# A change to a kernel

A Trainium2 kernel in raw Bass. Each change is traced through the code before it is run; then its result is given, and at the end why.

## The inputs

From the reference program:

~~~python
D_MODEL = 1024
BATCH = 1
SEQ = 1024
DEPTH = 1
GRID_W = 64
CTX_LEN = 256
D_RNN = D_MODEL
LRU_BLOCKS = 8
LRU_BLOCK_W = D_RNN // LRU_BLOCKS
LRU_CONV_W = 4
LRU_CONV_LEFT = 2
LRU_C = 8.0
NA_HEADS = 16
HEAD_DIM = 64
D_ATT = NA_HEADS * HEAD_DIM
NA_ROWS = 8
NA_COLS = 16
ROPE_BASE = 10000.0
D_FF = ((8 * D_MODEL // 3 + 127) // 128) * 128
FFN_CONV_W = 3
FFN_CONV_LEFT = 1
N_MOD = 6
EPS = 1e-6
NEG_INF = -1e30
IN_SPLITS = (D_RNN, D_RNN + D_ATT, D_RNN + 2 * D_ATT, 2 * D_RNN + 2 * D_ATT, 2 * D_RNN + 3 * D_ATT, 2 * D_RNN + 3 * D_ATT + D_MODEL)
IN_COLS = 2 * D_RNN + 3 * D_ATT + 2 * D_MODEL
CTX_KV_COLS = D_RNN + 2 * D_ATT
kernel_name = 'hybrid_rglru_natten_dit_block'
_drawn_inputs = setup_inputs
def setup_inputs(seed: int = 0) -> dict:
    key = jax.random.key(seed)
    ks = jax.random.split(key, 32)
    L = DEPTH
    def nrm(k, shape, scale):
        return jax.random.normal(k, shape, jnp.float32) * scale
    a0 = jax.random.uniform(ks[15], (L, 2, D_RNN), jnp.float32, 0.9, 0.999)
    return {
        'x': nrm(ks[0], (BATCH, SEQ, D_MODEL), 1.0),
        'c': nrm(ks[1], (BATCH, D_MODEL), 1.0),
        'ctx': nrm(ks[2], (BATCH, CTX_LEN, D_MODEL), 1.0),
        'c_ctx': nrm(ks[3], (D_MODEL,), 1.0),
        'w_mod': nrm(ks[4], (L, D_MODEL, N_MOD * D_MODEL), 0.5 * D_MODEL ** -0.5),
        'b_mod': nrm(ks[5], (L, N_MOD * D_MODEL), 0.02),
        'norm_mix_g': 1.0 + nrm(ks[6], (L, D_MODEL), 0.02),
        'norm_ffn_g': 1.0 + nrm(ks[7], (L, D_MODEL), 0.02),
        'w_in': nrm(ks[8], (L, D_MODEL, IN_COLS), D_MODEL ** -0.5),
        'lru_conv_w': nrm(ks[9], (L, LRU_CONV_W, D_RNN), LRU_CONV_W ** -0.5),
        'lru_conv_b': nrm(ks[10], (L, D_RNN), 0.02),
        'lru_wa': nrm(ks[11], (L, 2, LRU_BLOCKS, LRU_BLOCK_W, LRU_BLOCK_W), LRU_BLOCK_W ** -0.5),
        'lru_ba': nrm(ks[12], (L, 2, D_RNN), 0.02),
        'lru_wx': nrm(ks[13], (L, 2, LRU_BLOCKS, LRU_BLOCK_W, LRU_BLOCK_W), LRU_BLOCK_W ** -0.5),
        'lru_bx': nrm(ks[14], (L, 2, D_RNN), 0.02),
        'lru_lambda': jnp.log(a0) - jnp.log1p(-a0),
        'q_norm_g': 1.0 + nrm(ks[16], (L, HEAD_DIM), 0.02),
        'k_norm_g': 1.0 + nrm(ks[17], (L, HEAD_DIM), 0.02),
        'na_rpb': nrm(ks[18], (L, NA_HEADS, 2 * NA_ROWS - 1, 2 * NA_COLS - 1), 0.1),
        'w_rnn_out': nrm(ks[19], (L, D_RNN, D_MODEL), D_RNN ** -0.5),
        'w_na_out': nrm(ks[20], (L, D_ATT, D_MODEL), D_ATT ** -0.5),
        'w_out': nrm(ks[21], (L, D_MODEL, D_MODEL), D_MODEL ** -0.5),
        'w_up': nrm(ks[22], (L, D_MODEL, 2 * D_FF), D_MODEL ** -0.5),
        'ffn_conv_w': nrm(ks[23], (L, FFN_CONV_W, 2 * D_FF), FFN_CONV_W ** -0.5),
        'ffn_conv_b': nrm(ks[24], (L, 2 * D_FF), 0.02),
        'w_down': nrm(ks[25], (L, D_FF, D_MODEL), D_FF ** -0.5),
    }
def setup_inputs(seed=0):
    import zlib
    import numpy as np
    out = dict(_drawn_inputs(seed))
    spreads = {}
    factors = {'ctx': 4.167,
     'norm_mix_g': 8.0,
     'norm_ffn_g': 8.0,
     'lru_conv_b': 5.432,
     'lru_ba': 8.0,
     'lru_bx': 8.0,
     'q_norm_g': 8.0,
     'k_norm_g': 8.0,
     'na_rpb': 39.143,
     'ffn_conv_b': 8.0}
    for name, (base, spread) in spreads.items():
        noise = np.random.default_rng([zlib.crc32(name.encode()), seed]).standard_normal(out[name].shape)
        drawn = base * np.exp(spread * noise) if base else spread * noise
        out[name] = __import__('jax').numpy.asarray(drawn.astype(out[name].dtype))
    for name, factor in factors.items():
        out[name] = (out[name] * factor).astype(out[name].dtype)
    return out
~~~

## The kernel

This version passes the check below. Parts that the changes do not touch are left out, as marked.

~~~python
from contextlib import ExitStack
import numpy as np
import concourse.bass as bass
from concourse import mybir
F32 = mybir.dt.float32
F32R = mybir.dt.float32r
ALU = mybir.AluOpType
ACT = mybir.ActivationFunctionType
AX_X = mybir.AxisListType.X
P = 128
D = 1024
KC = D // P
T = 1024
C = 256
N = C + T
GW = 64
HD = 64
PAIRS = KC
NT = T // P
NCT = C // P
# ... lines 21 to 28 left out
HALF = 512
assert sum(GROUPS) == FC
KEY_ROW0 = [min(max(2 * t - WIN // 2, 0), 2 * NT - WIN) for t in range(NT)]
KEY_ROWS = [9 if 2 <= t <= 5 else 8 for t in range(NT)]
BIAS_ROW0 = [KEY_ROW0[t] - 2 * t + WIN - 1 for t in range(NT)]
BIAS_ROWS = 14
def three_passes(pe, out, w_hi, w_lo, x_hi, x_lo, chunks):
    last = None
# ... lines 37 to 39 left out
        last = pe.matmul(out, w_lo(k), x_hi(k), start=False, stop=(k == chunks - 1))
    return last
def build(nc, xT, ctxT, svec, w_mod, b_mod, gains, w_fm, w_qkv, lru_w, lru_p, qk_g, rpb,
          w_mix, w_ff, ffn_p, consts, outT, yr_d, yn_d, smr_d, smn_d, bias_d):
    with ExitStack() as top:
        def sem(name):
            return top.enter_context(nc.semaphore(name))
        def sbuf(stack, name, shape, dt=F32):
            return stack.enter_context(nc.sbuf_tensor(name, shape, dt))
        def psum(stack, name, shape):
            return stack.enter_context(nc.psum_tensor(name, shape, F32))
# ... lines 51 to 92 left out
        root = sem("a_root")
        scaled = sem("a_scaled")
        hi_done = sem("a_hi")
        dve_step = sem("a_dve_step")
        bias_set = [sem(f"a_bias_set{n}") for n in range(2)]
# ... lines 98 to 167 left out
                def then(ins):
                    steps[0] += 1
                    ins.then_inc(dve_step, 1)
                    dve.wait_ge(dve_step, steps[0])
# ... lines 172 to 221 left out
XR, Q0, Q1, Q2, G, MR, MN = range(7)
# ... lines 223 to 226 left out
Q_TILES = NT + NCT
ATT = 2 * NT
def mixer_block(nc, sem, sbuf, psum, w_fm, w_qkv, lru_w, qk_g, bias_d, consts,
                eps, lrup, decay, xnh, xnl, yr_d, yn_d, smr_d, smn_d):
    with ExitStack() as st:
# ... lines 232 to 236 left out
        bias = sbuf(st, "bias", [P, 2, BIAS_ROWS + 2, GW])
        cst = sbuf(st, "cst", [P, P + 3 * GW + 2 * NT * HD])
        gqk = sbuf(st, "gqk", [P, 2, HD])
# ... lines 240 to 242 left out
        lw = sbuf(st, "lw", [P, 4, P])
        lp = sbuf(st, "lp", [P, 15])
        stat = sbuf(st, "stat", [P, ATT, 7])
        ysc = sbuf(st, "ysc", [P, ATT, 2])
        ytmp = sbuf(st, "ytmp", [P, 2, HD])
        zero = sbuf(st, "zero", [P, 3])
        one = sbuf(st, "one", [P, 1])
        ytok = sbuf(st, "ytok", [P, 4, P])
# ... lines 251 to 256 left out
        with ExitStack() as rnn:
# ... lines 258 to 260 left out
            xc = sbuf(rnn, "xc", [P, N])
            h0 = sbuf(rnn, "h0", [P, N])
            gD = sbuf(rnn, "gD", [P, N])
            gR = sbuf(rnn, "gR", [P, N])
            gI = sbuf(rnn, "gI", [P, N])
            gA = sbuf(rnn, "gA", [P, N])
            gel = sbuf(rnn, "gel", [P, T])
        att = st.enter_context(ExitStack())
        qpS = sbuf(att, "qpS", [P, 2, T], F32R)
        qrS = sbuf(att, "qrS", [P, 2, T], F32R)
        kS = sbuf(att, "kS", [P, 2, T], F32R)
        kX = sbuf(att, "kX", [P, 2, T], F32R)
        kcS = sbuf(att, "kcS", [P, 2, C], F32R)
        kcX = sbuf(att, "kcX", [P, 2, C], F32R)
        vS = sbuf(att, "vS", [P, Q_TILES, 2, P], F32R)
        with ExitStack() as rot:
            qrot = sbuf(rot, "qrot", [P, T])
            krot = sbuf(rot, "krot", [P, T])
            swp = sbuf(rot, "swp", [P, T])
        probT = [[sbuf(att, f"probT{part}{n}", [P, 7, P], F32R) for n in range(2)] for part in "HL"]
        prob = [sbuf(att, f"prob{n}", [P, 13, GW]) for n in range(2)]
        f_ps = [psum(st, f"f_ps{b}", [P, HALF]) for b in range(2)]
        q_ps = [psum(st, f"q_ps{b}", [P, HALF]) for b in range(2)]
        t_ps = [psum(st, f"t_ps{b}", [P, HALF]) for b in range(2)]
        o_ps = [psum(st, f"o_ps{b}", [P, HALF]) for b in range(2)]
        tr_banks = t_ps + o_ps
        raw_in = [sem(f"b_raw_in{s}") for s in range(3)]
        w_hi = sem("b_w_hi")
        w_lo = sem("b_w_lo")
        f_full = sem("b_f_full")
# ... lines 291 to 300 left out
        dve_step = sem("b_dve_step")
        rms_root = sem("b_rms_root")
        yr_ready = sem("b_yr_ready")
        yr_out = sem("b_yr_out")
# ... lines 305 to 318 stand in the diff
        set_done = sem("b_set_done")
        qk_done = sem("b_qk_done")
        bound_done = sem("b_bound_done")
        exp_done = sem("b_exp_done")
        pt_full = sem("b_pt_full")
        pt_hi = sem("b_pt_hi")
        pt_lo = sem("b_pt_lo")
        pv_done = sem("b_pv_done")
        y_step = sem("b_y_step")
        y_done = sem("b_y_done")
        yt_full = sem("b_yt_full")
# ... lines 330 to 337 left out
            return (fh[:, s, :, :].rearrange("p k c -> p (k c)"), fl[:, s, :, :].rearrange("p k c -> p (k c)"))
        values = qkv[:, :, 2 * P:3 * P].rearrange("p t (h f) -> p t h f", f=HD)
        def raw_wait(eng, u, i):
# ... lines 341 to 347 stand in the diff
            def _(sp):
                sp.dma_start(cst[:, :], consts).then_inc(const_in, 16)
                sp.dma_start(gqk[:, :, :], bass.AP(tensor=qk_g.tensor, offset=0, ap=[[0, P], [HD, 2], [1, HD]]))\
                  .then_inc(const_in, 16)
                def load(u, i):
                    if u in (Q0, Q1, Q2):
                        src = w_qkv[bass.ds(i, 1), :, 1024 * (u - Q0):1024 * (u - Q0) + 1024]
                    else:
                        src = w_fm[bass.ds(i * 4 + (u - 3 if u else 0), 1), :, :]
# ... lines 357 to 362 left out
                def store(dst, i, half, src, done):
                    rows = dst[bass.ds(i, 1), :, :] if half is None else \
                        dst[bass.ds(i, 1), :, HALF * half:HALF * half + HALF]
                    sp.dma_start(rows.rearrange("a p t -> (a p) t"), src).then_inc(done, 16)
                def turn(i, first, last):
                    if not first:
                        sp.wait_ge(bound_done, i * ATT)
# ... lines 370 to 372 left out
                    if not first:
                        sp.wait_ge(f_full, i * F_USES)
# ... lines 375 to 409 left out
            def _(pool):
                pool.memset(ssq[:, :, :], 1.0).then_inc(set_done, 1)
                pool.memset(zero[:, :], 0.0).then_inc(set_done, 1)
                pool.memset(one[:, :], 1.0).then_inc(set_done, 1)
                pool.wait_ge(set_done, 3)
                pool.wait_ge(const_in, 32)
                def turn(i, first):
                    if not first:
                        pool.wait_ge(qk_done, i * ATT)
# ... lines 419 to 430 left out
                    pool.wait_ge(bias_done, i * 3 + 3)
                    copies = 0
                    for n, (src, t0, tiles) in enumerate(TR_JOBS):
# ... lines 434 to 451 stand in the diff
                def f_bank(i, j):
                    if j >= 2:
                        pe.wait_ge(f_free, i * F_USES + j - 1)
                    return f_ps[j % 2]
                def fm(i, j, u, slot, c0, c1):
                    bank = f_bank(i, j)
                    return three_passes(pe, bank[:, 0:c1 - c0], lambda k: fh[:, slot, k, :],
                                        lambda k: fl[:, slot, k, :], lambda k: xnh[:, k, c0:c1],
                                        lambda k: xnl[:, k, c0:c1], KC).then_inc(f_full, 1)
# ... lines 461 to 464 left out
                def q_tile(i, t):
                    c0 = C + P * t if t < NT else P * (t - NT)
                    w0 = 0 if t < NT else P
                    if t >= 2:
                        pe.wait_ge(q_free, i * Q_TILES + t - 1)
                    last = three_passes(pe, q_ps[t % 2][:, w0:384], lambda k: xnh[:, k, c0:c0 + P],
# ... lines 471 to 496 stand in the diff
                            src = (qkv[:, t, 0:P] if dst is qpS else qkv[:, NT + t, P:2 * P] if dst is kcS
                                   else (qrot if dst is qrS else krot)[:, P * t:P * t + P])
                            last = pe.transpose(tr_banks[n % 4][:, P * (t - t0):P * (t - t0) + P], src, ident)
                        last.then_inc(tr_full, 1)
                def scores(i, u):
                    t, h = u // 2, u % 2
                    a, b = (f_ps if u % 2 == 0 else q_ps)
                    if u >= 2:
                        pe.wait_ge(exp_done, i * ATT + u - 1)
                    r0 = KEY_ROW0[t]
                    inner = KEY_ROWS[t] == 9
# ... lines 508 to 511 left out
                    if inner:
                        for part, k in enumerate((kS, kX)):
                            rows = k[:, h, :].rearrange("p (r c) -> p r c", c=GW)[:, r0:r0 + 9:8, :]
                            pe.matmul(b[:, 0:P], q, rows, start=(part == 0), stop=(part == 1))
                    for part, k in enumerate((kcS, kcX)):
                        last = pe.matmul(b[:, P:P + C], qpS[:, h, P * t:P * t + P], k[:, h, :],
                                         start=(part == 0), stop=(part == 1))
                    last.then_inc(qk_done, 1)
                def prob_transposes(i, u):
                    p = prob[u % 2][:, :, :].rearrange("p r c -> p (r c)")
                    pe.wait_ge(exp_done, i * ATT + u + 1)
                    if u >= 1:
                        pe.wait_ge(pt_lo, i * (2 * ATT) + 2 * u - 1)
                    for b in range(4):
                        last = pe.transpose(t_ps[0][:, P * b:P * b + P], p[:, P * b:P * b + P], ident)
                    last.then_inc(pt_full, 1)
                    if u >= 1:
                        pe.wait_ge(pt_lo, i * (2 * ATT) + 2 * u)
# ... lines 530 to 535 left out
                def weighted_values(i, u):
                    t, h = u // 2, u % 2
                    out = o_ps[u % 2][:, 0:P]
                    pe.wait_ge(pt_lo, i * (2 * ATT) + 2 * u + 2)
                    if u == 0:
                        pe.wait_ge(v_lo, i + 1)
                    if u >= 2:
                        pe.wait_ge(y_done, i * ATT + u - 1)
# ... lines 544 to 553 left out
                    last.then_inc(pv_done, 1)
                def y_transposes(i, j):
                    pe.wait_ge(y_done, i * ATT + (8 * j + 8))
                    for b in range(4):
                        last = pe.transpose(o_ps[1][:, P * b:P * b + P], ytok[:, b, :], ident)
                    last.then_inc(yt_full, 1)
                def turn(i, first):
                    pe.wait_ge(w_lo, i * UNITS + XR + 1)
                    fm(i, 0, XR, 0, *SEGS[0])
                    if not first:
                        y_transposes(i - 1, 1)
# ... lines 565 to 598 stand in the diff
                            weighted_values(i, u - 1)
                    weighted_values(i, ATT - 1)
                    pe.wait_ge(exp_done, i * ATT + ATT)
# ... lines 602 to 607 left out
            def _(act):
                def split_hi(u, i):
                    raw_wait(act, u, i)
                    act.copy(hi_parts(u)[0], raw[:, RAW_SLOT[u], :]).then_inc(w_hi, 1)
                def f_evac(i, j, out, func, **kw):
                    act.wait_ge(f_full, i * F_USES + j + 1)
                    return act.activation(out, f_ps[j % 2][:, 0:out.shape[1]], func, **kw).then_inc(f_free, 1)
                def q_evac(i, t):
                    w0 = 0 if t < NT else P
                    act.wait_ge(q_full, i * Q_TILES + t + 1)
                    act.copy(qkv[:, t, w0:384], q_ps[t % 2][:, w0:384])
# ... lines 619 to 631 stand in the diff
                       .then_inc(decayed, 1)
                    act.activation(gR[:, :], gR[:, :], ACT.Tanh, scale=lp[:, 13 + d:14 + d])
                    act.wait_ge(decayed, 4 * i + 2 * d + 1)
                    act.activation(gD[:, :], gA[:, :], ACT.Square).then_inc(decayed, 1)
                def root(i, d):
                    act.wait_ge(one_minus, 2 * i + d + 1)
                    act.activation(gD[:, :], gD[:, :], ACT.Sqrt).then_inc(rooted, 1)
                def tr_high(i, jobs):
                    for n in jobs:
                        dst, t0, tiles = TR_JOBS[n]
                        if dst is kcS:
                            act.wait_ge(yr_ready, i + 1)
                        act.wait_ge(tr_full, i * len(TR_JOBS) + n + 1)
                        for h, rows in enumerate(HEAD_ROWS):
# ... lines 646 to 651 stand in the diff
                def soft(i, u):
                    b = (f_ps if u % 2 == 0 else q_ps)[1]
                    act.wait_ge(bound_done, i * ATT + u + 1)
                    rows = KEY_ROWS[u // 2]
                    act.activation(prob[u % 2][:, 0:rows, :], prob[u % 2][:, 0:rows, :], ACT.Exp,
                                   bias=stat[:, u, 4:5], accum_out=stat[:, u, 5:6])
                    act.activation(prob[u % 2][:, 9:13, :], b[:, P:P + C].rearrange("p (r c) -> p r c", c=GW),
                                   ACT.Exp, bias=stat[:, u, 4:5], accum_out=stat[:, u, 6:7])\
                       .then_inc(exp_done, 1)
                def probT_high(i, u):
                    act.wait_ge(pt_full, i * (2 * ATT) + 2 * u + 1)
                    if u >= 2:
                        act.wait_ge(pv_done, i * ATT + u - 1)
                    act.copy(probT[0][u % 2][:, 0:4, :], t_ps[0][:, :].rearrange("p (a b) -> p a b", b=P))\
                       .then_inc(pt_hi, 1)
                    act.wait_ge(pt_full, i * (2 * ATT) + 2 * u + 2)
                    if KEY_ROWS[u // 2] == 9:
                        act.copy(probT[0][u % 2][0:GW, 4, :], t_ps[1][0:GW, 0:P])
                    act.copy(probT[0][u % 2][:, 5:7, :], t_ps[1][:, P:3 * P].rearrange("p (a b) -> p a b", b=P))\
                       .then_inc(pt_hi, 1)
                def y_evac(i, j):
                    act.wait_ge(yt_full, i * 2 + (j + 1))
                    if not (isinstance(i, int) and i == 0 and j == 0):
                        act.wait_ge(yt_out, i * 32 + j * 16)
                    act.copy(yT[:, :], o_ps[1][:, :]).then_inc(yt_ready, 1)
                def branch_gate(i, first, j):
                    if j or not first:
                        act.wait_ge(stage_out, i * 64 + j * 16)
                    f_evac(i, 17 + j, stage[:, :], ACT.Sigmoid)
                act.wait_ge(set_done, 3)
                split_hi(XR, 0)
                def turn(i, first, last):
                    if not first:
                        act.wait_ge(qk_done, i * ATT)
                    for u in (Q0, Q1, Q2):
                        split_hi(u, i)
                    f_evac(i, 0, pad[:, 2:2 + C], ACT.Copy)
                    if not first:
# ... lines 690 to 726 stand in the diff
                    for u in range(ATT):
                        probT_high(i, u)
                        if u + 2 < ATT:
# ... lines 730 to 738 left out
            def _(dve):
                def split_lo(u, i):
                    raw_wait(dve, u, i)
                    dve.wait_ge(w_hi, i * UNITS + u + 1)
                    hi, lo = hi_parts(u)
                    dve.tensor_tensor(lo, raw[:, RAW_SLOT[u], :], hi.bitcast(F32), ALU.subtract).then_inc(w_lo, 1)
                steps = [0]
                def then(ins):
                    steps[0] += 1
                    ins.then_inc(dve_step, 1)
                    dve.wait_ge(dve_step, base[0] + steps[0])
                base = [0]
# ... lines 751 to 769 left out
                def head_squares(i, t):
                    g0 = 0 if t < NT else 2
                    dve.wait_ge(q_free, i * Q_TILES + t + 1)
                    dve.tensor_reduce(ssq[:, t, g0:4], sqs[:, t % 2, HD * g0:256].rearrange("p (g f) -> p g f", f=HD),
                                      AX_X, ALU.add).then_inc(sq_used, 1)
                def gated_input(i, d):
                    dve.wait_ge(f_free, i * F_USES + 9 + 6 * d)
                    then(dve.tensor_tensor(gI[:, :], gI[:, :], xc[:, :], ALU.mult))
                def complement(i, d):
                    dve.wait_ge(decayed, 4 * i + 2 * d + 2)
                    dve.scalar_tensor_tensor(gD[:, :], gD[:, :], 1.0, gR[:, :], ALU.add, ALU.mult)\
                       .then_inc(one_minus, 1)
                def scan(i, d):
                    dve.wait_ge(rooted, 2 * i + d + 1)
                    then(dve.tensor_tensor(gI[:, :], gI[:, :], gD[:, :], ALU.mult))
                    if d == 0:
                        dve.tensor_tensor_scan(h0[:, :], gA[:, :], gI[:, :], 0.0, ALU.mult, ALU.add)\
                           .then_inc(gates_free, 1)
                    else:
                        then(dve.tensor_tensor_scan(gI[:, C - 1::-1], gA[:, C - 1::-1], gI[:, C - 1::-1], 0.0,
                                                    ALU.mult, ALU.add))
                        then(dve.tensor_tensor_scan(gI[:, N - 1:C - 1:-1], gA[:, N - 1:C - 1:-1],
                                                    gI[:, N - 1:C - 1:-1], gI[:, 0:1], ALU.mult, ALU.add))
                        last = dve.tensor_tensor(h0[:, C:N], h0[:, C:N], gI[:, C:N], ALU.add)
                        then(last)
                def rnn_out(i):
                    dve.wait_ge(f_free, i * F_USES + 17)
                    dve.tensor_tensor(gel[:, :], gel[:, :], h0[:, C:N], ALU.mult).then_inc(yr_ready, 1)
                def head_norm(i, col, tiles, g):
                    x = qkv[:, 0:tiles, P * col:P * col + P].rearrange("p t (h f) -> p t h f", f=HD)
# ... lines 800 to 811 stand in the diff
                    x = qkv[:, 0:NT, P * col:P * col + P].rearrange("p t (h f) -> p t h f", f=HD)
                    dve.tensor_tensor(o4, x, cosT.unsqueeze(2).broadcast_to([P, NT, 2, HD]), ALU.mult)
                    for h in range(2):
# ... lines 815 to 820 left out
                    dve.tensor_tensor(out, out, swp[:, :], ALU.add).then_inc(done, 1)
                def tr_low(i, jobs):
                    for n in jobs:
                        dst, t0, tiles = TR_JOBS[n]
                        cols = slice(P * t0, P * (t0 + tiles))
                        dve.wait_ge(tr_hi, i * len(TR_JOBS) + n + 1)
                        for h, rows in enumerate(HEAD_ROWS):
                            last = dve.tensor_tensor(dst[HEAD_ROWS[1 - h], h, cols],
                                                     tr_banks[n % 4][rows, 0:P * tiles],
                                                     dst[rows, h, cols].bitcast(F32), ALU.subtract)
                        last.then_inc(tr_lo, 1)
                def v_low(i):
# ... lines 833 to 839 stand in the diff
                    e = BIAS_ROW0[t] - 1 + inner
                    p = prob[u % 2]
                    dve.wait_ge(qk_done, i * ATT + u + 1)
                    dve.tensor_reduce(stat[:, u, 0:1], b[:, P:P + C], AX_X, ALU.max)
                    last = dve.tensor_tensor_reduce(
                        out=p[:, inner:8, :], in0=a[:, 0:HALF - GW * inner].rearrange("p (r c) -> p r c", c=GW),
                        in1=bias[:, h, e:e + 8 - inner, :], scale=1.0, scalar=-3.0e38, op0=ALU.add, op1=ALU.max,
                        accum_out=stat[:, u, 1:2])
                    if inner:
                        last = dve.tensor_tensor_reduce(
# ... lines 850 to 884 stand in the diff
                def turn(i, first, last):
                    base[0] = 1 + i * STEPS
                    steps[0] = 0
# ... lines 888 to 909 stand in the diff
                    dve.tensor_scalar(v, v, -0.5 / HD, -0.5 * EPS, ALU.mult, ALU.add)
# ... lines 911 to 945 stand in the diff
        wh = sbuf(st, "wh_c", [P, 2, KC, P], F32R)
        wl = sbuf(st, "wl_c", [P, 2, KC, P], F32R)
        ah = [sbuf(st, f"ah{n}", [P, KC, T], F32R) for n in range(2)]
# ... lines 949 to 958 left out
        part = sem("c_part")
# ... lines 960 to 962 left out
        with nc.Block() as block:
# ... lines 964 to 973 left out
            def _(pool):
# ... lines 975 to 980 left out
                for n in range(2, units):
                    src = (smr_d, smn_d, xT)[n // KC]
                    pool.wait_ge(free, 2 * n - 2)
                    pool.dma_start(aux[:, n % 2, :], src[n % KC]).then_inc(aux_in[n % 2], 16)
# ... lines 985 to 1102 left out
        squared, sq_used, root, rstd_done = sem("d_squared"), sem("d_sq_used"), sem("d_root"), sem("d_rstd")
# ... lines 1104 to 1283 left out
    col = np.arange(GW)
# ... lines 1285 to 1300 left out
    tiles = lambda a: a.reshape(NT, P, HD).transpose(1, 0, 2).reshape(P, NT * HD)
# ... lines 1302 to 1308 left out
    cols = lambda v: v.reshape(-1, P).T
    blocks = lambda w: w.reshape(w.shape[0] // P, P, w.shape[1] // P, P).transpose(2, 1, 0, 3)
    w_in = a["w_in"][0].reshape(KC, P, 7, KC, P)
    fm = w_in[:, :, [0, 3, 5, 6]].transpose(3, 2, 1, 0, 4).reshape(4 * KC, P, D)
# ... lines 1313 to 1350 left out
~~~

## The check

Each version is built for the chip and then run in the instruction-level simulator with its race detector on. The run must end, and the outputs must be finite and agree with the reference within bounds. A version can fail by a data race, a semaphore race, a deadlock, NaN or inf, wrong values, a read of memory that it has not written, or a refusal by the build. The simulator fills memory that was never written with NaN and refuses most reads of bytes that still belong to an earlier tile.

## Change 1, to the kernel above

~~~diff
--- before.py
+++ after.py
@@ -305,14 +305,15 @@
         stage_out = sem("b_stage_out")
         rope_q = sem("b_rope_q")
         rope_k = sem("b_rope_k")
-        k_normed = sem("b_k_normed")
+        normed = sem("b_normed")
         tr_full = sem("b_tr_full")
         tr_hi = sem("b_tr_hi")
         tr_lo = sem("b_tr_lo")
         v_hi = sem("b_v_hi")
         v_lo = sem("b_v_lo")
         zeroed = sem("b_zeroed")
-        exchanged = sem("b_exchanged")
+        high_exchanged = sem("b_high_exchanged")
+        low_exchanged = sem("b_low_exchanged")
         bias_in = sem("b_bias_in")
         bias_done = sem("b_bias_done")
         const_in = sem("b_const_in")
@@ -341,7 +342,9 @@
             use, uses = RAW_USE[u]
             eng.wait_ge(raw_in[RAW_SLOT[u]], (i * uses + use + 1) * 16)
         SEGS = ((0, C), (C, C + HALF), (C + HALF, N))
-        TR_JOBS = ((qpS, 0, 4), (qpS, 4, 4), (kcS, 0, 2), (qrS, 0, 4), (qrS, 4, 4), (kS, 0, 4), (kS, 4, 4))
+        TR_JOBS = ((kcS, 0, 2), (kS, 0, 4), (kS, 4, 4), (qpS, 0, 4), (qpS, 4, 4), (qrS, 0, 4), (qrS, 4, 4))
+        GATES_AFTER = {1: (0, (0, 1)), 2: (0, (2, 3)), 3: (0, (4, 5)),
+                       7: (1, (0, 1)), 8: (1, (2, 3)), 9: (1, (4, 5))}
         HEAD_ROWS = (slice(0, HD), slice(HD, P))
         with nc.Block() as block:
             @block.sync
@@ -434,18 +437,17 @@
                         if src is kS or src is kcS:
                             pool.wait_ge(tr_lo, i * len(TR_JOBS) + n + 1)
                             cols = slice(P * t0, P * (t0 + tiles))
-                            for h in range(2):
-                                for r in range(2):
-                                    if copies:
-                                        pool.wait_ge(exchanged, i * 12 + copies)
-                                    copies += 1
-                                    part = src[HEAD_ROWS[r], h, cols].bitcast(F32)
-                                    pool.tensor_tensor((kX if src is kS else kcX)[HEAD_ROWS[1 - r], h, cols],
-                                                       part, one[HEAD_ROWS[r], :].broadcast_to(part.shape),
-                                                       ALU.mult).then_inc(exchanged, 1)
+                            for h, rows in enumerate(HEAD_ROWS):
+                                if copies:
+                                    pool.wait_ge(low_exchanged, i * 6 + copies)
+                                copies += 1
+                                part = src[HEAD_ROWS[1 - h], h, cols].bitcast(F32)
+                                pool.tensor_tensor((kX if src is kS else kcX)[rows, h, cols], part,
+                                                   one[HEAD_ROWS[1 - h], :].broadcast_to(part.shape),
+                                                   ALU.mult).then_inc(low_exchanged, 1)
                 turn(0, True)
                 with pool.Fori(1, PAIRS) as i:
-                    pool.wait_ge(exchanged, i * 12)
+                    pool.wait_ge(low_exchanged, i * 6)
                     turn(i, False)
             @block.tensor
             def _(pe):
@@ -471,26 +473,23 @@
                                         lambda k: xnl[:, k, c0:c0 + P], lambda k: qh[:, k, w0:384],
                                         lambda k: ql[:, k, w0:384], KC)
                     last.then_inc(q_full, 1)
-                def gates(i, d):
-                    if d == 0:
+                def gate_pieces(i, d, pieces):
+                    if d == 0 and pieces[0] == 0:
                         pe.wait_ge(lw_in, i * 16 + 16)
                         pe.wait_ge(conv_done, i + 1)
-                    j = 3 + 6 * d
-                    for g in range(2):
-                        for c0, c1 in SEGS:
-                            bank = f_bank(i, j)
-                            pe.matmul(bank[:, 0:c1 - c0], lw[:, 2 * g + d, :], xc[:, c0:c1],
-                                             start=True, stop=True).then_inc(f_full, 1)
-                            j += 1
+                    for n in pieces:
+                        c0, c1 = SEGS[n % 3]
+                        bank = f_bank(i, 3 + 6 * d + n)
+                        pe.matmul(bank[:, 0:c1 - c0], lw[:, 2 * (n // 3) + d, :], xc[:, c0:c1],
+                                  start=True, stop=True).then_inc(f_full, 1)
                 def transposes(i, jobs):
                     for n in jobs:
                         dst, t0, tiles = TR_JOBS[n]
                         if n == 0:
-                            pe.wait_ge(k_normed, i + 1)
-                        if n == 3:
+                            pe.wait_ge(normed, i * 2 + 2)
+                            pe.wait_ge(rope_k, i + 1)
+                        if n == 5:
                             pe.wait_ge(rope_q, i + 1)
-                        if n == 5:
-                            pe.wait_ge(rope_k, i + 1)
                         if n >= 4:
                             pe.wait_ge(tr_lo, i * len(TR_JOBS) + n - 3)
                         for t in range(t0, t0 + tiles):
@@ -565,34 +564,30 @@
                     fm(i, 1, XR, 0, *SEGS[1])
                     fm(i, 2, XR, 0, *SEGS[2])
                     pe.wait_ge(w_lo, i * UNITS + Q2 + 1)
-                    for t in range(4):
+                    for t in range(Q_TILES):
                         q_tile(i, t)
-                    gates(i, 0)
-                    for t in range(4, 7):
-                        q_tile(i, t)
-                    gates(i, 1)
-                    for t in range(7, Q_TILES):
-                        q_tile(i, t)
+                        if t in GATES_AFTER:
+                            gate_pieces(i, *GATES_AFTER[t])
                     fm_block(i, 15, G, SEGS[1:])
                     pe.wait_ge(w_lo, i * UNITS + MR + 1)
                     fm(i, 17, MR, 0, *SEGS[1])
+                    fm(i, 18, MR, 0, *SEGS[2])
                     transposes(i, range(0, 3))
-                    fm(i, 18, MR, 0, *SEGS[2])
-                    transposes(i, range(3, 5))
                     pe.wait_ge(w_lo, i * UNITS + MN + 1)
                     fm(i, 19, MN, 1, *SEGS[1])
-                    transposes(i, range(5, 7))
+                    transposes(i, range(3, 7))
                     fm(i, 20, MN, 1, *SEGS[2])
                     pe.wait_ge(f_free, i * F_USES + F_USES)
                     pe.wait_ge(q_free, i * Q_TILES + Q_TILES)
                     pe.wait_ge(tr_lo, i * len(TR_JOBS) + len(TR_JOBS))
-                    pe.wait_ge(exchanged, i * 12 + 12)
+                    pe.wait_ge(high_exchanged, i * 6 + 6)
+                    pe.wait_ge(low_exchanged, i * 6 + 6)
                     scores(i, 0)
                     scores(i, 1)
                     for u in range(ATT):
-                        prob_transposes(i, u)
                         if u + 2 < ATT:
                             scores(i, u + 2)
+                        prob_transposes(i, u)
                         if u == 9:
                             y_transposes(i, 0)
                         if u >= 1:
@@ -619,13 +614,13 @@
                     if t >= 2:
                         act.wait_ge(sq_used, i * Q_TILES + t - 1)
                     act.activation(sqs[:, t % 2, w0:256], q_ps[t % 2][:, w0:256], ACT.Square).then_inc(q_free, 1)
-                def gates(i, d):
-                    if d == 1:
+                def gate_pieces(i, d, pieces):
+                    if d == 1 and pieces[0] == 0:
                         act.wait_ge(gates_free, i + 1)
-                    for g, out in enumerate((gR, gI)):
-                        for n, (c0, c1) in enumerate(SEGS):
-                            f_evac(i, 3 + 6 * d + 3 * g + n, out[:, c0:c1], ACT.Sigmoid,
-                                   bias=lp[:, 5 + 2 * g + d:6 + 2 * g + d])
+                    for n in pieces:
+                        c0, c1 = SEGS[n % 3]
+                        f_evac(i, 3 + 6 * d + n, (gR, gI)[n // 3][:, c0:c1], ACT.Sigmoid,
+                               bias=lp[:, 5 + 2 * (n // 3) + d:6 + 2 * (n // 3) + d])
                 def decays(i, d):
                     act.wait_ge(f_free, i * F_USES + 9 + 6 * d)
                     act.activation(gA[:, :], gR[:, :], ACT.Exp, scale=lp[:, 11 + d:12 + d])\
@@ -646,6 +641,12 @@
                             last = act.copy(dst[rows, h, P * t0:P * (t0 + tiles)],
                                             tr_banks[n % 4][rows, 0:P * tiles])
                         last.then_inc(tr_hi, 1)
+                        if dst is kS or dst is kcS:
+                            act.wait_ge(tr_hi, i * len(TR_JOBS) + n + 1)
+                            for h, rows in enumerate(HEAD_ROWS):
+                                act.copy((kX if dst is kS else kcX)[HEAD_ROWS[1 - h], h, P * t0:P * (t0 + tiles)],
+                                         dst[rows, h, P * t0:P * (t0 + tiles)].bitcast(F32))\
+                                    .then_inc(high_exchanged, 1)
                 def v_high(i):
                     act.wait_ge(yr_ready, i + 1)
                     act.copy(vS[:, :, :, 0:HD], values).then_inc(v_hi, 1)
@@ -690,37 +691,34 @@
                         y_evac(i - 1, 1)
                     f_evac(i, 1, pad[:, 261:261 + HALF], ACT.Copy)
                     f_evac(i, 2, pad[:, 261 + HALF:261 + T], ACT.Copy)
-                    for t in range(4):
+                    for t in range(Q_TILES):
                         q_evac(i, t)
-                    split_hi(G, i)
-                    gates(i, 0)
-                    q_evac(i, 4)
-                    decays(i, 0)
-                    q_evac(i, 5)
-                    root(i, 0)
-                    q_evac(i, 6)
-                    gates(i, 1)
-                    q_evac(i, 7)
-                    decays(i, 1)
-                    split_hi(MR, i)
-                    q_evac(i, 8)
-                    q_evac(i, 9)
-                    root(i, 1)
+                        if t in GATES_AFTER:
+                            gate_pieces(i, *GATES_AFTER[t])
+                        if t == 3:
+                            decays(i, 0)
+                        if t == 4:
+                            root(i, 0)
+                        if t == 5:
+                            split_hi(G, i)
+                        if t == 6:
+                            split_hi(MR, i)
                     act.wait_ge(sq_used, i * Q_TILES + Q_TILES)
                     act.activation(rstd[:, 0, :, :], ssq[:, :, :], ACT.Sqrt, bias=eps[:, :], scale=1.0 / HD)\
                        .then_inc(rms_root, 1)
+                    decays(i, 1)
+                    root(i, 1)
                     f_evac(i, 15, gel[:, 0:HALF], ACT.Gelu_apprx_tanh)
                     f_evac(i, 16, gel[:, HALF:T], ACT.Gelu_apprx_tanh)
                     split_hi(MN, i)
                     branch_gate(i, first, 0)
+                    branch_gate(i, first, 1)
                     tr_high(i, range(0, 3))
-                    branch_gate(i, first, 1)
-                    tr_high(i, range(3, 5))
+                    v_high(i)
                     if not last:
                         split_hi(XR, i + 1)
                     branch_gate(i, first, 2)
-                    v_high(i)
-                    tr_high(i, range(5, 7))
+                    tr_high(i, range(3, 7))
                     branch_gate(i, first, 3)
                     soft(i, 0)
                     soft(i, 1)
@@ -800,12 +798,7 @@
                     then(dve.tensor_tensor(x, x, ssq[:, 0:tiles, 2 * col:2 * col + 2].unsqueeze(3)
                                            .broadcast_to([P, tiles, 2, HD]), ALU.mult))
                     gb = g.unsqueeze(1).unsqueeze(1).broadcast_to([P, tiles, 2, HD])
-                    last = dve.tensor_tensor(x, x, gb, ALU.mult)
-                    if col == 0:
-                        then(last)
-                    else:
-                        last.then_inc(k_normed, 1)
-                        dve.wait_ge(k_normed, i + 1)
+                    dve.tensor_tensor(x, x, gb, ALU.mult).then_inc(normed, 1)
                 def rotate(i, col, out, done):
                     o4 = out.rearrange("p (t h f) -> p t h f", h=2, f=HD)
                     s4 = swp[:, :].rearrange("p (t h f) -> p t h f", h=2, f=HD)
@@ -833,7 +826,13 @@
                     dve.wait_ge(v_hi, i + 1)
                     dve.tensor_tensor(vS[:, :, :, HD:P], values, vS[:, :, :, 0:HD].bitcast(F32), ALU.subtract)\
                        .then_inc(v_lo, 1)
-                def bound(i, u):
+                def mark(ins):
+                    steps[0] += 1
+                    ins.then_inc(dve_step, 1)
+                    return steps[0]
+                def needs(step):
+                    dve.wait_ge(dve_step, base[0] + step)
+                def raw_maxima(i, u):
                     t, h = u // 2, u % 2
                     a, b = (f_ps if u % 2 == 0 else q_ps)
                     inner = KEY_ROWS[t] == 9
@@ -850,35 +849,54 @@
                             out=p[:, 0:9:8, :], in0=b[:, 0:P].rearrange("p (r c) -> p r c", c=GW),
                             in1=bias[:, h, BIAS_ROWS:, :], scale=1.0, scalar=-3.0e38, op0=ALU.add, op1=ALU.max,
                             accum_out=stat[:, u, 2:3])
-                    then(last)
-                    then(dve.tensor_reduce(stat[:, u, 3:4], stat[:, u, 0:2 + inner], AX_X, ALU.max))
-                    dve.tensor_scalar(stat[:, u, 4:5], stat[:, u, 3:4], -1.0, None, ALU.mult)\
-                       .then_inc(bound_done, 1)
-                def probT_low(i, u):
-                    dve.wait_ge(pt_hi, i * (2 * ATT) + 2 * u + 1)
-                    dve.tensor_tensor(probT[1][u % 2][:, 0:4, :], t_ps[0][:, :].rearrange("p (a b) -> p a b", b=P),
-                                      probT[0][u % 2][:, 0:4, :].bitcast(F32), ALU.subtract).then_inc(pt_lo, 1)
-                    dve.wait_ge(pt_hi, i * (2 * ATT) + 2 * u + 2)
-                    if KEY_ROWS[u // 2] == 9:
-                        dve.tensor_tensor(probT[1][u % 2][0:GW, 4, :], t_ps[1][0:GW, 0:P],
-                                          probT[0][u % 2][0:GW, 4, :].bitcast(F32), ALU.subtract)
-                    dve.tensor_tensor(probT[1][u % 2][:, 5:7, :],
-                                      t_ps[1][:, P:3 * P].rearrange("p (a b) -> p a b", b=P),
-                                      probT[0][u % 2][:, 5:7, :].bitcast(F32), ALU.subtract).then_inc(pt_lo, 1)
-                def y_out(i, u):
-                    t, h = u // 2, u % 2
-                    dve.wait_ge(exp_done, i * ATT + u + 1)
-                    then(dve.tensor_tensor(ysc[:, u, 0:1], stat[:, u, 5:6], stat[:, u, 6:7], ALU.add))
-                    then(dve.reciprocal(ysc[:, u, 1:2], ysc[:, u, 0:1]))
-                    dve.wait_ge(pv_done, i * ATT + u + 1)
-                    then(dve.tensor_scalar(ytmp[:, u % 2, :], o_ps[u % 2][:, 0:HD], ysc[:, u, 1:2], None, ALU.mult))
-                    if u == 8:
-                        dve.wait_ge(yt_full, i * 2 + 1)
-                    if u == 0 and not (isinstance(i, int) and i == 0):
-                        dve.wait_ge(yt_full, i * 2)
-                    dve.scalar_tensor_tensor(ytok[:, t % 4, HD * h:HD * h + HD], o_ps[u % 2][:, HD:P],
-                                             ysc[:, u, 1:2], ytmp[:, u % 2, :], ALU.mult, ALU.add)\
-                       .then_inc(y_done, 1)
+                    return mark(last)
+                def probT_low(i, u, bank):
+                    inner = KEY_ROWS[u // 2] == 9
+                    hi, lo = probT[0][u % 2], probT[1][u % 2]
+                    dve.wait_ge(pt_hi, i * (2 * ATT) + (2 * u + bank + 1))
+                    if bank == 0:
+                        dve.tensor_tensor(lo[:, 0:4, :], t_ps[0][:, :].rearrange("p (a b) -> p a b", b=P),
+                                          hi[:, 0:4, :].bitcast(F32), ALU.subtract).then_inc(pt_lo, 1)
+                    else:
+                        if inner:
+                            dve.tensor_tensor(lo[0:GW, 4, :], t_ps[1][0:GW, 0:P], hi[0:GW, 4, :].bitcast(F32),
+                                              ALU.subtract)
+                        dve.tensor_tensor(lo[:, 5:7, :], t_ps[1][:, P:3 * P].rearrange("p (a b) -> p a b", b=P),
+                                          hi[:, 5:7, :].bitcast(F32), ALU.subtract).then_inc(pt_lo, 1)
+                def attention_step(i, low, bound, out):
+                    if bound is not None:
+                        maxima = raw_maxima(i, bound)
+                    if out is not None:
+                        dve.wait_ge(exp_done, i * ATT + out + 1)
+                        total = mark(dve.tensor_tensor(ysc[:, out, 0:1], stat[:, out, 5:6], stat[:, out, 6:7], ALU.add))
+                    if bound is not None:
+                        needs(maxima)
+                        inner = KEY_ROWS[bound // 2] == 9
+                        top = mark(dve.tensor_reduce(stat[:, bound, 3:4], stat[:, bound, 0:2 + inner], AX_X, ALU.max))
+                    if out is not None:
+                        needs(total)
+                        inverse = mark(dve.reciprocal(ysc[:, out, 1:2], ysc[:, out, 0:1]))
+                    if bound is not None:
+                        needs(top)
+                        dve.tensor_scalar(stat[:, bound, 4:5], stat[:, bound, 3:4], -1.0, None, ALU.mult)\
+                           .then_inc(bound_done, 1)
+                    if low is not None:
+                        probT_low(i, low, 0)
+                        probT_low(i, low, 1)
+                    if out is not None:
+                        t, h = out // 2, out % 2
+                        needs(inverse)
+                        dve.wait_ge(pv_done, i * ATT + out + 1)
+                        half = mark(dve.tensor_scalar(ytmp[:, out % 2, :], o_ps[out % 2][:, 0:HD], ysc[:, out, 1:2],
+                                                      None, ALU.mult))
+                        if out == 8:
+                            dve.wait_ge(yt_full, i * 2 + 1)
+                        if out == 0 and not (isinstance(i, int) and i == 0):
+                            dve.wait_ge(yt_full, i * 2)
+                        needs(half)
+                        dve.scalar_tensor_tensor(ytok[:, t % 4, HD * h:HD * h + HD], o_ps[out % 2][:, HD:P],
+                                                 ysc[:, out, 1:2], ytmp[:, out % 2, :], ALU.mult, ALU.add)\
+                           .then_inc(y_done, 1)
                 dve.wait_ge(const_in, 32)
                 then(dve.tensor_scalar(gqk[:, 0, :], gqk[:, 0, :], HD ** -0.5, None, ALU.mult))
                 split_lo(XR, 0)
@@ -888,22 +906,18 @@
                     for u in (Q0, Q1, Q2):
                         split_lo(u, i)
                     conv(i, first)
-                    for t in range(4):
+                    for t in range(Q_TILES):
                         head_squares(i, t)
-                    split_lo(G, i)
-                    gated_input(i, 0)
-                    head_squares(i, 4)
-                    complement(i, 0)
-                    head_squares(i, 5)
-                    scan(i, 0)
-                    head_squares(i, 6)
+                        if t == 3:
+                            gated_input(i, 0)
+                            complement(i, 0)
+                        if t == 4:
+                            scan(i, 0)
+                        if t == 5:
+                            split_lo(G, i)
+                        if t == 6:
+                            split_lo(MR, i)
                     gated_input(i, 1)
-                    head_squares(i, 7)
-                    complement(i, 1)
-                    split_lo(MR, i)
-                    head_squares(i, 8)
-                    head_squares(i, 9)
-                    scan(i, 1)
                     dve.wait_ge(rms_root, i + 1)
                     rt, v = rstd[:, 0, :, :], ssq[:, :, :]
                     then(dve.reciprocal(rt, rt))
@@ -911,35 +925,34 @@
                     then(dve.tensor_tensor(rstd[:, 1, :, :], rt, rt, ALU.mult))
                     then(dve.tensor_tensor(v, v, rstd[:, 1, :, :], ALU.mult))
                     then(dve.scalar_tensor_tensor(v, v, 1.5, rt, ALU.add, ALU.mult))
+                    head_norm(i, 1, Q_TILES, gqk[:, 1, :])
                     head_norm(i, 0, NT, gqk[:, 0, :])
-                    rotate(i, 0, qrot[:, :], rope_q)
+                    complement(i, 1)
+                    scan(i, 1)
+                    dve.wait_ge(normed, i * 2 + 1)
+                    rotate(i, 1, krot[:, :], rope_k)
                     rnn_out(i)
                     split_lo(MN, i)
-                    head_norm(i, 1, Q_TILES, gqk[:, 1, :])
                     tr_low(i, range(0, 3))
-                    rotate(i, 1, krot[:, :], rope_k)
-                    tr_low(i, range(3, 5))
+                    dve.wait_ge(normed, i * 2 + 2)
+                    rotate(i, 0, qrot[:, :], rope_q)
                     if not last:
                         split_lo(XR, i + 1)
+                    tr_low(i, range(3, 7))
                     v_low(i)
-                    tr_low(i, range(5, 7))
                     dve.wait_ge(bias_done, 3 * i + 3)
                     dve.wait_ge(yr_out, i * 16 + 16)
-                    bound(i, 0)
-                    bound(i, 1)
+                    attention_step(i, None, 0, None)
+                    attention_step(i, None, 1, None)
                     for u in range(ATT):
-                        probT_low(i, u)
-                        if u + 2 < ATT:
-                            bound(i, u + 2)
-                        if u >= 1:
-                            y_out(i, u - 1)
-                    y_out(i, ATT - 1)
+                        attention_step(i, u, u + 2 if u + 2 < ATT else None, u - 1 if u >= 1 else None)
+                    attention_step(i, None, None, ATT - 1)
                     assert steps[0] == STEPS, steps[0]
                 turn(0, True, False)
                 with dve.Fori(1, PAIRS - 1) as i:
                     turn(i, False, False)
                 turn(PAIRS - 1, False, True)
-STEPS = 3 + 1 + 6 + 1 + 1 + 1 + 4 + 1 + 3 + 3 + ATT * 5 - 1
+STEPS = 3 + 1 + 6 + 1 + 1 + 1 + 4 + 1 + 3 + 3 + ATT * 5 - 2
 def merge_block(nc, sem, sbuf, psum, xT, w_mix, mod, x1, yr_d, yn_d, smr_d, smn_d):
     with ExitStack() as st:
         raw = sbuf(st, "raw_c", [P, 2, 1024])
~~~

### Trace

**Step 1. Hunks in order.**
- Semaphores: `k_normed` becomes `normed`; `exchanged` splits into `high_exchanged` and `low_exchanged`.
- `TR_JOBS` is reordered with kcS and kS first; `GATES_AFTER` is new.
- Pool: only low halves go to kX/kcX, two per job, counted by 6.
- PE: `gate_pieces`, new waits in `transposes`, a new turn order, and `scores(i, u + 2)` moved before `prob_transposes(i, u)` (f_ps, q_ps, t_ps, prob).
- ACT: `gate_pieces`, high copies into kX/kcX, a new turn order.
- DVE: `head_norm` counts `normed`; `bound`, `probT_low` and `y_out` are merged into `attention_step` with `mark`/`needs` (stat, ysc, ytmp, prob, probT); `STEPS` drops by one.

**Step 2. Do the exchange halves cover kX?** Job 0 is kcS and jobs 1 and 2 are kS. For head h, `tr_high` leaves the high part in `dst[HEAD_ROWS[h], h]`, and ACT copies it to `HEAD_ROWS[1 - h]` of kX. Pool reads the low part from `HEAD_ROWS[1 - h]` after `tr_lo` and writes it to `HEAD_ROWS[h]`. All 128 partitions are written and the two writers are disjoint. Three jobs times two gives 6 on each semaphore, matching `i * 6 + 6`. ACT's re-read of its own output is held by `act.wait_ge(tr_hi, i * len(TR_JOBS) + n + 1)`. The previous pair's kX reads end before `act.wait_ge(qk_done, i * ATT)`.

**Step 3. Transposes.** Bank is `n % 4`. Job 4 reuses bank 0 after `tr_lo` reaches 1, and job 6 reuses bank 2 after 3. Job 0 waits for `normed` at 2i+2 and for `rope_k`, so kcS, kS and qpS sources are ready; job 5 waits for `rope_q`. All three semaphores are raised on the DVE without needing any later PE job: `rope_q` follows `tr_low(0..2)`, which needs only jobs 0 to 2. There is no cycle here.

**Step 4. Gate pieces.** PE after t=1, 2, 3 takes j=3,4, then 5,6, then 7,8; after t=7, 8, 9 it takes 9 to 14. ACT walks the same sequence. At j=3 PE needs `f_free` 2, and ACT has already evacuated 0, 1 and 2. `decays(i, 0)` at t=3 needs `f_free` 9, reached by its own j=8. `root(i, 0)` at t=4 needs `complement(i, 0)`, which the DVE runs after `head_squares(3)`. The d=1 pieces wait for `gates_free`, raised by `scan(i, 0)` after t=4. `root(i, 1)` needs `complement(i, 1)`, behind the head norms, which need only `rms_root`. The order closes.

**Step 5. Weight slots.** MR is split at t=6 into slot 0 after ACT evacuated XR's uses 0 to 2. XR for i+1 is split after `branch_gate` 0 and 1, so uses 17 and 18 are over. The order G, MR, MN, XR still fits `w_hi`. SP's wait lines are left out, so its own order cannot be read.

**Step 6. Can `rotate(i, 0)` overwrite swp too early?** The earlier rotation ends by raising `rope_k`. `tr_low(0)` waits for `tr_hi`, which follows PE's wait on `rope_k`, so the last swp read has completed. The rnn buffers share space with the att ones. kcS is now job 0, so `act.wait_ge(yr_ready, i + 1)` precedes every transposed write, and krot follows `scan(i, 1)`, whose last result is waited for.

**Step 7. Step count.** `attention_step` marks maxima, total, top, inverse and half: five per unit, as before. `head_norm` for column 0 loses one `then`, hence -2 instead of -1. With both bound and out present, marks 1, 2, 3, 4, 5 are waited for in that order. On one in-order queue each threshold names its own instruction.

**Step 8. Score banks after the move.** For u=0, PE runs `scores(i, 2)` after `exp_done` reaches 1, meaning `soft(i, 0)` is over. f_ps was read by `raw_maxima(0)` and `soft(0)`, both finished, so the PSUM overwrite is ordered.

**Step 9. Who holds prob for that same trip?** `prob` has two buffers, so units 0 and 2 both use `prob[0]`. PE's order is now `scores(i, 2)` and then `prob_transposes(i, 0)`, which reads `p = prob[u % 2]` in four transposes into t_ps[0] and more for t_ps[1] (those lines are left out).

The DVE's trip u=0 is `attention_step(i, 0, 2, None)`. Its first action is `raw_maxima(i, 2)`, which writes `out=p[:, inner:8, :]`, with `p = prob[u % 2]`, again `prob[0]`. Its only wait is `dve.wait_ge(qk_done, i * ATT + u + 1)`, value 3 for i=0. That value comes from the last matmul of `scores(i, 2)`, which stands before the transposes in PE's queue. It says nothing about them.

Does an earlier DVE wait cover it? Before this point come only `attention_step` for bounds 0 and 1, plus `bias_done` and `yr_out`. None follows the transposes of unit 0. In the old code `probT_low(i, 0)` ran first and waited for `pt_hi` 2, which ACT raises after `pt_full` 2, after PE's last read of `prob[0]`. The new `attention_step` calls `probT_low(i, low, 0)` only after `raw_maxima`, so that chain comes too late.

**Step 10. Other trips.** At u=5 the DVE's last relevant wait is `pt_hi` for unit 4, while bound 7 overwrites `prob[1]`, holding unit 5's probabilities. `qk_done` 8 precedes `prob_transposes(i, 5)`. At u=13, bound 15 does the same. At u=14 and 15 there is no bound. So fourteen trips per pair have the unordered write. The transposes could also take raw scores in place of exponentials, which would give wrong values as well.

**Step 11. Does a hang come first?** PE needs `exp_done` 1 for `scores(2)` and has it. ACT runs `probT_high(0)` before the later soft. DVE reaches `probT_low(0)` after bound 2, needing nothing further from PE than `qk_done` 3. The loop advances, so the run reaches the conflict rather than stopping.

**Step 12. Forecast.** The exchange, gate and counter changes close. The write of `prob[u % 2]` by `raw_maxima(i, u + 2)` against PE's read in `prob_transposes(i, u)` has no ordering semaphore, starting with the first pair, unit 0. The race detector is expected to report it before any output is compared.

Verdict before the run: it fails with a data race (chance of passing: 3 in 100).

### Result

The version failed with a data race.

~~~text
RaceCondition: Single-core race (core 0)
WRITE(prob0) without proper synchronization with prior op READ(prob0) which is PE instruction #915, but this WRITE is only synchronized with PE instructions through #914.
Prior Instruction I-1322 :  PE Matmult wait:S[b_exp_done]>=1 out=[dt.float32@t_ps0_set:[[512, 128], [1, 128]]] in=[dt.float32@cst_set:[[1344, 128], [1, 128]], dt.float32@prob0_set:[[832, 128], [1, 128]]] start_tensor_calc=True stop_tensor_calc=True is_transpose=True tile_size=(128, 128) tile_position=(0, 0) 
Current Instruction I-4316 : DVE TENSOR_TENSOR_REDUCE_ADD_MAX out=[dt.float32@prob0_set:[[832, 128], [1, 512]], dt.float32@stat_set+15:[[112, 128], [1, 1]]] in=[dt.float32@f_ps0_set:[[512, 128], [1, 512]], dt.float32@bias_set+256:[[2048, 128], [1, 512]], -300000000000000000000000000000000000000, 1] isa_opcode=174 verify=True op_name=TENSOR_TENSOR_REDUCE_ADD_MAX rd1_en=True subdim=0 shape=CustomDveShape.TTSS imm2=0.0 row=1 perf_max=0 stateful=False 
~~~

## Trying a fix

Step 9 found this: the DVE write is `raw_maxima(i, 2)` into prob0, the PE read #915 opens `prob_transposes(i, 0)`, and #914 is where `qk_done` stops. One repair is a DVE wait for `pt_full` of unit u - 2, which keeps the new PE order; restoring the old order would undo the change.

~~~diff
--- before.py
+++ after.py
@@ -841,4 +841,6 @@
                     dve.wait_ge(qk_done, i * ATT + u + 1)
                     dve.tensor_reduce(stat[:, u, 0:1], b[:, P:P + C], AX_X, ALU.max)
+                    if u >= 2:
+                        dve.wait_ge(pt_full, i * (2 * ATT) + 2 * u - 2)
                     last = dve.tensor_tensor_reduce(
                         out=p[:, inner:8, :], in0=a[:, 0:HALF - GW * inner].rearrange("p (r c) -> p r c", c=GW),
~~~

Unit u - 2 ends `pt_full` at 2(u - 2) + 2 = 2u - 2 within its pair, the count ACT already awaits before reading t_ps[1], so every read of that prob buffer precedes the write. The transposes need only `exp_done` of their unit and `pt_lo` of the unit before, both available earlier, so no cycle forms. `STEPS` is unchanged. The remaining risk is a fault in later units or pairs, which the first run never reached. Chance of passing: 88 in 100.

The patched version passed the check.

The run confirms the patch, though not on a chip: with the wait for `pt_full` 2u - 2 the version passes. It cures the fault and keeps the change's PE order. It gives up the overlap of unit u's transposes with the DVE's `prob` writes for unit u + 2. That the count covers the last transpose, and that no other wait stands there, rests on left-out lines of `prob_transposes`; swapping the two PE calls back was another place. The wait is not the only repair that keeps the new PE order: calling both halves of `probT_low` ahead of `raw_maxima` in `attention_step` would hold the write through `pt_hi`. Neither was run.

## Why change 1 failed

A semaphore raised by an instruction orders nothing issued after it; the code and the message show this. Before the change, `probT_low(i, u)` stood ahead of `bound(i, u + 2)`, so its `pt_hi` wait protected the write. On the PE, `prob_transposes(i, u)` stood ahead of `scores(i, u + 2)`, so the wait for `qk_done` protected it as well. The change took away both orders. The Trainium skill's architecture overview calls engines independent processors and unsynced access to one memory a real hazard, so a chip could transpose raw scores of unit u + 2. Not run.

The trace in hindsight. The forecast was right. Step 9 decided it, and step 10's fourteen trips (u = 0 to 13) recount correctly. Step 5 left SP's own order open, and step 9 named unseen transposes for `t_ps[1]`; the printed first transpose was enough for the fault. The patched version keeps the exchange, the gate order and `STEPS`, and its pass shows no fault in them that the simulator's check can see.

To carry over. When a software pipeline is reordered so that the producer of unit u+2 is issued before the consumer of unit u, check for every buffer that the two units share that a wait, or a chain of orderings, puts the write for unit u+2 after the last read of unit u, on every engine.
